# A change to a kernel

A Trainium2 kernel in Tile. Each change is traced through the code before it is run; then its result is given, and at the end why.

## The inputs

From the reference program:

~~~python
D_MODEL = 2048
BATCH = 1
SEQ = 512
DEPTH = 1
CHUNK = 64
PLE_DIM = 256
EPS = 1e-6
ATT_HEAD_DIM = 64
ATT_WIDTH = D_MODEL // 2
ATT_HEADS = ATT_WIDTH // ATT_HEAD_DIM
BAND_CHUNKS = 9
MAX_REL_DIST = 256
GLA_HEADS = 4
GLA_WIDTH = D_MODEL // 2
GLA_DV = GLA_WIDTH // GLA_HEADS
GLA_KEY_WIDTH = GLA_WIDTH // 2
GLA_DK = GLA_KEY_WIDTH // GLA_HEADS
GLA_GATE_RANK = 16
GLA_GATE_TAU = 16.0
MIX_WIDTH = ATT_WIDTH + GLA_WIDTH
IN_SPLITS = (ATT_WIDTH, ATT_WIDTH, ATT_WIDTH,
             GLA_KEY_WIDTH, GLA_KEY_WIDTH,
             GLA_WIDTH, GLA_WIDTH,
             GLA_GATE_RANK)
IN_PROJ_WIDTH = sum(IN_SPLITS)
D_FF = 5632
CONV_WIDTH = 3
kernel_name = "hybrid_chunked_attn_gla_convffn_ple"
_drawn_inputs = setup_inputs
def setup_inputs(seed: int = 0) -> dict:
    key = jax.random.key(seed)
    ks = jax.random.split(key, 20)
    f32 = jnp.float32
    def nrm(k, shape, scale):
        return jax.random.normal(k, shape, f32) * scale
    def gain(k, shape):
        return 1.0 + 0.05 * jax.random.normal(k, shape, f32)
    return {
        "x": nrm(ks[0], (BATCH, SEQ, D_MODEL), 1.0),
        "p": nrm(ks[1], (DEPTH, BATCH, SEQ, PLE_DIM), 1.0),
        "norm_mix_w": gain(ks[2], (DEPTH, D_MODEL)),
        "w_in": nrm(ks[3], (DEPTH, D_MODEL, IN_PROJ_WIDTH), D_MODEL ** -0.5),
        "att_rel_bias": nrm(ks[4], (DEPTH, ATT_HEADS, 2 * MAX_REL_DIST + 1), 0.3),
        "w_gla_gate_up": nrm(ks[5], (DEPTH, GLA_GATE_RANK, GLA_KEY_WIDTH), GLA_GATE_RANK ** -0.5),
        "b_gla_gate": nrm(ks[6], (DEPTH, GLA_KEY_WIDTH), 0.5),
        "gla_norm_w": gain(ks[7], (DEPTH, GLA_DV)),
        "w_out": nrm(ks[8], (DEPTH, MIX_WIDTH, D_MODEL), MIX_WIDTH ** -0.5),
        "norm_ffn_w": gain(ks[9], (DEPTH, D_MODEL)),
        "w_ffn_up": nrm(ks[10], (DEPTH, D_MODEL, 2 * D_FF), D_MODEL ** -0.5),
        "w_ffn_conv": nrm(ks[11], (DEPTH, CONV_WIDTH, 2 * D_FF), CONV_WIDTH ** -0.5),
        "b_ffn_conv": nrm(ks[12], (DEPTH, 2 * D_FF), 0.02),
        "w_ffn_down": nrm(ks[13], (DEPTH, D_FF, D_MODEL), D_FF ** -0.5),
        "norm_ple_w": gain(ks[14], (DEPTH, D_MODEL)),
        "w_ple_gate": nrm(ks[15], (DEPTH, D_MODEL, D_MODEL), D_MODEL ** -0.5),
        "w_ple_proj": nrm(ks[16], (DEPTH, PLE_DIM, D_MODEL), PLE_DIM ** -0.5),
        "final_norm_w": gain(ks[17], (D_MODEL,)),
    }
def setup_inputs(seed=0):
    import zlib
    import numpy as np
    out = dict(_drawn_inputs(seed))
    spreads = {}
    factors = {'gla_norm_w': 2.707, 'b_ffn_conv': 4.21, 'norm_ple_w': 21.289, 'att_rel_bias': 3.219}
    for name, (base, spread) in spreads.items():
        noise = np.random.default_rng([zlib.crc32(name.encode()), seed]).standard_normal(out[name].shape)
        drawn = base * np.exp(spread * noise) if base else spread * noise
        out[name] = __import__('jax').numpy.asarray(drawn.astype(out[name].dtype))
    for name, factor in factors.items():
        out[name] = (out[name] * factor).astype(out[name].dtype)
    return out
~~~

## The kernel

This version passes the check below. Parts that the changes do not touch are left out, as marked.

~~~python
from contextlib import ExitStack
import concourse.bass as bass
import concourse.tile as tile
from concourse import mybir
from concourse.masks import make_identity
from concourse._compat import with_exitstack
F32 = mybir.dt.float32
F32R = mybir.dt.float32r
I32 = mybir.dt.int32
AF = mybir.ActivationFunctionType
ALU = mybir.AluOpType
P = 128
T = 512
D = 2048
KD = D // P
CHUNK = 64
NCH = T // CHUNK
TT = T // P
# ... lines 19 to 38 stand in the diff
    nc.gpsimd.memset(ones, 1.0)
    epst = cp.tile([P, 1], F32, name="epst")
    nc.gpsimd.memset(epst, EPS)
    warm = cp.tile([P, 1], F32, name="warm")
    nc.scalar.activation(warm, ones[:, 0:1], AF.Copy)
    pw = pa.tile([P, T], F32, tag="aux", name="pw")
    for _ in range(11):
        nc.tensor.matmul(pw[:, :P], ones, ones, start=True, stop=True)
# ... lines 47 to 62 stand in the diff
                between()
            c = slice(i * w, (i + 1) * w)
            nc.sync.dma_start(raw[:, c], src[:, c])
            nc.scalar.activation(hi[:, c], raw[:, c], AF.Copy)
            nc.vector.tensor_tensor(lo[:, c], raw[:, c], hi[:, c].bitcast(F32), ALU.subtract)
        return hi, lo
    def mm3(po, whi, wlo, act, start, stop):
        nc.tensor.matmul(po, whi, act[:, 0, :], start=start, stop=False)
        nc.tensor.matmul(po, whi, act[:, 1, :], start=False, stop=False)
        nc.tensor.matmul(po, wlo, act[:, 0, :], start=False, stop=stop)
    def proj(po, srcs, acts, name, order=None):
        nk = len(acts)
        order = list(order or range(nk))
        per = 8
        tiles = {}
        for i, kt in enumerate(order):
            h = kt // per
            if h not in tiles:
                tiles[h] = srcs[h] if isinstance(srcs[h], tuple) else wtile(srcs[h], f"{name}_{h}")
            hi, lo = tiles[h]
            o = (kt % per) * P
            mm3(po, hi[:, o:o + P], lo[:, o:o + P], acts[kt], i == 0, i == nk - 1)
    def split(dst, src):
        nc.scalar.activation(dst[:, 0, :], src, AF.Copy)
        nc.vector.tensor_tensor(dst[:, 1, :], src, dst[:, 0, :].bitcast(F32), ALU.subtract)
    def split_scaled(dst, src, col):
        nc.scalar.activation(dst[:, 0, :], src, AF.Copy, scale=col)
        nc.vector.scalar_tensor_tensor(dst[:, 1, :], src, col, dst[:, 0, :].bitcast(F32), ALU.mult, ALU.subtract)
    def sq_acc(src, first, cl=slice(0, T)):
        if first:
            nc.scalar.activation(acc[:, cl], src, AF.Square)
        else:
            s = tp.tile([P, T], F32, tag="sq", name="sq")[:, cl]
            nc.scalar.activation(s, src, AF.Square)
            nc.vector.tensor_tensor(acc[:, cl], acc[:, cl], s, ALU.add)
    def rstd_tok(parts, n, dst):
# ... lines 99 to 111 left out
        nc.vector.scalar_tensor_tensor(dst, t, 1.5, y, ALU.add, ALU.mult)
    def rstd_bc(rt):
        nt = rt.shape[1]
        dg = tp.tile([P, T], F32, tag="dg", name="dg", bufs=1)
        for t in range(nt):
            nc.vector.tensor_scalar(dg[:, t * P:(t + 1) * P], ident, rt[:, t:t + 1], None, ALU.mult)
        pb = psum_aux("pb")[:, :nt * P]
        nc.tensor.matmul(pb, ones, dg[:, :nt * P], start=True, stop=True)
        return pb
    def rstd_wide(sumsq, n, dst):
        c = sumsq.shape[1]
        ms = psum_aux("msw")[:, :c]
        nc.tensor.matmul(ms, ones, sumsq, start=True, stop=True)
        nc.scalar.activation(dst, ms, AF.Ln, scale=1.0 / n, bias=epst)
        a = tp.tile([P, T], F32, tag="nwa", name="nwa", bufs=1)[:, :c]
        t = tp.tile([P, T], F32, tag="dg", name="nwt", bufs=1)[:, :c]
        nc.vector.tensor_scalar(a, ms, 1.0 / n, EPS, ALU.mult, ALU.add)
        nc.scalar.activation(dst, dst, AF.Exp, scale=-0.5)
        nc.vector.tensor_tensor(t, dst, dst, ALU.mult)
        nc.vector.scalar_tensor_tensor(t, t, -0.5, a, ALU.mult, ALU.mult)
# ... lines 132 to 139 stand in the diff
    gnw = cols[:, 4 * KD + 4:4 * KD + 6]
    h1 = []
    def load_input(kt):
        if kt == 0:
            nc.sync.dma_start(cols, A["cols"])
        xt = xslot(kt, f"x0_{kt}")
        nc.sync.dma_start(xt, A["x"][kt])
        h = slot(kt, f"h1_{kt}")
        split_scaled(h, xt, nmix[:, kt:kt + 1])
        h1.append(h)
        return xt
    def vproj(src, V, start=False):
        for c in range(2):
            ps = [psum_mm(f"v{c}_{t}") for t in range(TT)]
            for kp in range(KD // 2):
                first = start and c == 0
                xs = []
                if first and kp > 0:
                    xs.append(load_input(2 * kp))
                hi, lo = wtile(src[c, kp], f"wv{c}_{kp}", 2 if first and kp < 2 else 1,
# ... lines 160 to 166 left out
                for j in range(2):
                    kt = 2 * kp + j
                    wh = hi[:, j * T:(j + 1) * T]
                    wl = lo[:, j * T:(j + 1) * T]
                    for t in range(TT):
                        sl = slice(t * P, (t + 1) * P)
                        nc.tensor.matmul(ps[t], h1[kt][:, 0, sl], wh, start=kt == 0, stop=False)
                        nc.tensor.matmul(ps[t], h1[kt][:, 0, sl], wl, start=False, stop=False)
                        nc.tensor.matmul(ps[t], h1[kt][:, 1, sl], wh, start=False, stop=kt == KD - 1)
            for t in range(TT):
                nc.scalar.activation(V[:, t, c * T:(c + 1) * T], ps[t], AF.Copy, scale=rtok[:, t:t + 1])
    def first_stats():
        rstd_tok([acc], D, rtok)
        nc.scalar.activation(rb, rstd_bc(rtok), AF.Copy)
    onorm = []
    def gate_block(j):
        pr = psum_mm("pr")
        proj(pr, [A["w_blk"][24 + j, i] for i in range(2)], h1, f"wr{j}")
        r = tp.tile([P, T], F32, tag="sq", name="r")
        nc.vector.tensor_tensor(r, pr, rb, ALU.mult)
# ... lines 187 to 195 stand in the diff
            causal = gp.tile([P, P], I32, name="causal")
            nc.gpsimd.memset(causal, 1)
            nc.gpsimd.affine_select(causal, causal, pattern=[[1, P]], compare_op=ALU.is_ge, fill=0, base=0, channel_multiplier=-1)
            attn_t = []
            for i in range(2):
                t = gp.tile([P, T], F32, name=f"attnT{i}")
                nc.gpsimd.memset(t, 0.0)
                attn_t.append(t)
            V = vp.tile([P, TT, 1024], F32, tag="V", name="Vg")
# ... lines 205 to 213 stand in the diff
            nc.scalar.activation(g3[:, :, 0:16], gl3, AF.Copy)
            nc.vector.tensor_tensor(g3[:, :, 16:32], gl3, g3[:, :, 0:16].bitcast(F32), ALU.subtract)
            plr = psum_mm("plr")
            for kt in range(KD):
                w = glh[:, kt * 32:kt * 32 + P]
                nc.tensor.matmul(plr, w, h1[kt][:, 0, :], start=kt == 0, stop=False)
                nc.tensor.matmul(plr, w, h1[kt][:, 1, :], start=False, stop=kt == KD - 1)
            lr = gp.tile([P, T], F32, name="lr")[0:32]
            nc.vector.tensor_tensor(lr, plr[0:32, :], rb[0:32, :], ALU.mult)
            def gt(name, tag, bufs=1, cols=T):
                return gp.tile([P, cols], F32, tag=tag, name=name, bufs=bufs)
            def gla_proj(hd):
                pz = psum_aux("pz")
# ... lines 227 to 229 left out
                nc.scalar.activation(e, pz, AF.Abs, bias=b)
                nc.scalar.activation(e, e, AF.Exp, scale=-1.0)
                nc.scalar.activation(e, e, AF.Ln, bias=1.0)
# ... lines 233 to 238 left out
                last = cs3[:, :, CHUNK - 1:CHUNK]
# ... lines 240 to 270 left out
            def gla_core(hd, eb, en, dd, dec2):
# ... lines 272 to 290 left out
                at = attn_t[hd % 2]
# ... lines 292 to 295 left out
                for t in range(TT - 1):
                    pu = psum_aux("pu")[:, 0:256]
# ... lines 298 to 306 left out
                for vb in range(2):
                    po = psum_aux("po")
                    for t in range(TT):
                        sl = slice(t * P, (t + 1) * P)
                        c0 = hd * 256 + vb * P
# ... lines 312 to 316 left out
                    if vb == 0:
                        nc.scalar.activation(s2, ov, AF.Square)
                    else:
                        s3 = tp.tile([P, T], F32, tag="sq", name="s3")
                        nc.scalar.activation(s3, ov, AF.Square)
                        nc.vector.tensor_tensor(s2, s2, s3, ALU.add)
                    o.append(ov)
                rg = gt("rg", "rg")
                rstd_wide(s2, 256, rg)
                for vb in range(2):
                    nc.vector.scalar_tensor_tensor(o[vb], o[vb], gnw[:, vb:vb + 1], rg, ALU.mult, ALU.mult)
                    onorm.append(o[vb])
            st = gla_proj(0)
            for hd in range(1, 4):
                nxt = gla_proj(hd)
                gla_core(hd - 1, *st)
                st = nxt
            gate_block(0)
            gate_block(1)
            gla_core(3, *st)
# ... lines 337 to 343 stand in the diff
                qf = ap.tile([P, T], F32, tag="qkf", name="qf")
                nc.vector.scalar_tensor_tensor(qf, pq, 0.125, rb, ALU.mult, ALU.mult)
                Q = [ap.tile([P, T], F32R, tag=f"Q{s}", name=f"Q{s}") for s in range(2)]
                for s in range(2):
                    a, z = s * 64, 64 - s * 64
                    nc.scalar.activation(Q[s][a:a + 64], qf[a:a + 64], AF.Copy)
                    nc.vector.tensor_tensor(Q[s][z:z + 64], qf[a:a + 64], Q[s][a:a + 64].bitcast(F32), ALU.subtract)
                return Q
            def att_k(b):
                pk = psum_mm("pka")
                proj(pk, [A["w_blk"][8 + b, i] for i in range(2)], h1, f"wka{b}")
                kf = ap.tile([P, T], F32, tag="qkf", name="kf")
                nc.vector.tensor_tensor(kf, pk, rb, ALU.mult)
                Kh = [ap.tile([P, T], F32R, tag=f"Kh{s}", name=f"Kh{s}") for s in range(2)]
                Kl = [ap.tile([P, T], F32R, tag=f"Kl{s}", name=f"Kl{s}") for s in range(2)]
                for s in range(2):
                    a, z = s * 64, 64 - s * 64
                    nc.scalar.activation(Kh[s][a:a + 64], kf[a:a + 64], AF.Copy)
                    nc.scalar.activation(Kh[s][z:z + 64], kf[a:a + 64], AF.Copy)
# ... lines 363 to 388 left out
            def att_transpose(probs):
                PT = []
                for s in range(2):
                    pt = ap.tile([P, TT, T], F32, tag=f"PT{s}", name=f"PT{s}")
# ... lines 393 to 402 left out
            def att_out(b, PT):
                py = psum_aux("py")
                for kt in range(TT):
                    for s in range(2):
                        c0 = (2 * b + s) * 64
                        nc.tensor.matmul(py[s * 64:(s + 1) * 64, kt * P:T], Va[:, kt, c0:c0 + 64], PT[s][:, kt, kt * P:T],
                                         start=kt == 0, stop=kt == TT - 1)
                y = xslot(b, f"ya{b}")
                nc.vector.tensor_copy(y, py)
                ya.append(y)
            vproj(A["w_v_a"], Va)
            probs = None
            for b in range(9):
# ... lines 416 to 418 left out
                    gate_block(2)
                if b > 0:
                    PT = att_transpose(probs)
                if b < 8:
                    Kh, Kl = att_k(b)
                else:
                    gate_block(3)
                if b > 0:
# ... lines 427 to 583 stand in the diff
    return np.ascontiguousarray(w.reshape(k // 1024, 8, P, m // P, P).transpose(3, 0, 2, 1, 4).reshape(m // P, k // 1024, P, 1024))
def _vblocks(w):
    import numpy as np
    return np.ascontiguousarray(w.reshape(KD // 2, 2, P, 2, T).transpose(3, 0, 2, 1, 4).reshape(2, KD // 2, P, 1024))
def _layout(x, p, norm_mix_w, w_in, att_rel_bias, w_gla_gate_up, b_gla_gate, gla_norm_w,
            w_out, norm_ffn_w, w_ffn_up, w_ffn_conv, b_ffn_conv, w_ffn_down,
            norm_ple_w, w_ple_gate, w_ple_proj, final_norm_w):
    import numpy as np
    c = np.ascontiguousarray
    cols = lambda v: c(v.reshape(-1, P).T)
    wi = w_in[0]
    a = {
        "x": c(x[0].T).reshape(KD, P, T),
        "p": c(p[0, 0].T).reshape(2, P, T),
# ... lines 598 to 600 left out
        "w_blk": _blocks(np.concatenate([wi[:, 0:2048], wi[:, 3072:4096], wi[:, 5120:6144]], axis=1)),
        "w_v_a": _vblocks(wi[:, 2048:3072]),
        "w_v_g": _vblocks(wi[:, 4096:5120]),
        "w_gate": c(wi[:, 6144:6160].reshape(KD, P, 16).transpose(1, 0, 2).reshape(P, KD * 16)),
        "w_out": _blocks(w_out[0]),
        "w_up": _blocks(w_ffn_up[0]),
        "conv": c(np.concatenate([w_ffn_conv[0], b_ffn_conv[0][None]], axis=0).reshape(4, 2 * FB, P).transpose(2, 1, 0)),
        "w_ple_gate": _blocks(w_ple_gate[0]),
# ... lines 609 to 618 stand in the diff
def kernel(**inputs):
    import numpy as np
    import concourse.bacc as bacc
    from concourse.bass_utils import run_bass_kernel_spmd
    arrays = _layout(**{k: np.asarray(v) for k, v in inputs.items()})
    nc = bacc.Bacc("TRN2", target_bir_lowering=False, num_devices=1)
    A = {}
    for n, a in arrays.items():
        A[n] = nc.dram_tensor("in_" + n, a.shape, mybir.dt.from_np(a.dtype), kind="ExternalInput").ap()
    out = nc.dram_tensor("out_0", (KD, P, T), F32, kind="ExternalOutput").ap()
    with tile.TileContext(nc) as tc:
        encoder_block(tc, A, out)
    r = run_bass_kernel_spmd(nc, [{"in_" + n: a for n, a in arrays.items()}], core_ids=[0])
    y = r.results[0]["out_0"]
    return np.ascontiguousarray(y.reshape(D, T).T).reshape(1, T, D)
~~~

## The check

Each version is built for the chip and then run in the instruction-level simulator with its race detector on. The run must end, and the outputs must be finite and agree with the reference within bounds. A version can fail by a data race, a semaphore race, a deadlock, NaN or inf, wrong values, a read of memory that it has not written, or a refusal by the build. The simulator fills memory that was never written with NaN and refuses most reads of bytes that still belong to an earlier tile. Tile gives a tile its slot at its first write; tiles of one tag take their slots in the order in which the code first writes them, while other ready work may be reordered; a deadlock over slots is found when the kernel is built.

## Change 1, to the kernel above

~~~diff
--- before.py
+++ after.py
@@ -19,20 +19,33 @@
 EPS = 1e-6
 DFF = 5632
 FB = DFF // P
-GROUPS = (4, 8, 8, 8, 8, 8)
+CHUNKS = (16, 14, 14)
 TAU = 16.0
 NEG = -1.0e30
+OPS = ("R11", "R21", "R22", "N1", "T3", "N2", "T4")
+PRODUCTS = {"P1": ("L11", "R11", "A"), "P2": ("L12", "R21", "B"), "P6": ("S2", "N2", "A"), "P5": ("S1", "N1", "C"),
+            "P7": ("S3", "T3", "A"), "P3": ("S4", "R22", "C"), "P4": ("L22", "T4", "A")}
+PLAIN = ("P1", "P2", "P6", "P5", "P7", "P3", "P4")
+LATE_B = ("P1", "P3", "P6", "P5", "P7", "P2", "P4")
+HALVES = ("P1", "P2", "P6", "P7", "P4", "P5", "P3")
+RINGS = {"wr": ("r0", "r1", "r2"), "wh": ("h0", "h1", "h2"), "wl": ("l0", "l1", "l2"), "u": ("u0", "u1"),
+         "c": ("c0", "c1"), "x": ("x0", "x1")}
+PAIR_TAGS = ("r3", "r4", "r5", "r6", "r7", "u0", "u1", "c0")
+LATE = ("c1", "x0", "x1")
+RAW = ("L11", "L12", "S1", "S2", "S3", "S4", "L22")
 @with_exitstack
 def encoder_block(ctx: ExitStack, tc: tile.TileContext, A, out):
     nc = tc.nc
     PSUM = bass.MemoryType.PSUM
     cp = ctx.enter_context(tc.tile_pool(name="const", bufs=1))
-    hp = ctx.enter_context(tc.tile_pool(name="h", bufs=1))
-    xp = ctx.enter_context(tc.tile_pool(name="x", bufs=1))
-    wp = ctx.enter_context(tc.tile_pool(name="w", bufs=3))
     tp = ctx.enter_context(tc.tile_pool(name="tmp", bufs=2))
-    pm = ctx.enter_context(tc.tile_pool(name="pm", bufs=4, space=PSUM))
-    pa = ctx.enter_context(tc.tile_pool(name="pa", bufs=4, space=PSUM))
+    pg = ctx.enter_context(tc.tile_pool(name="pages", bufs=1))
+    dp = ctx.enter_context(tc.tile_pool(name="dram", bufs=1, space=bass.MemoryType.DRAM))
+    hctx = ExitStack()
+    hp = hctx.enter_context(tc.tile_pool(name="h", bufs=1))
+    pctx = ExitStack()
+    pm = pctx.enter_context(tc.tile_pool(name="pm", bufs=4, space=PSUM))
+    pa = pctx.enter_context(tc.tile_pool(name="pa", bufs=4, space=PSUM))
     ident = cp.tile([P, P], F32, name="ident")
     make_identity(nc, ident)
     ones = cp.tile([P, P], F32, name="ones")
@@ -47,16 +60,26 @@
     acc = cp.tile([P, T], F32, name="acc")
     rb = cp.tile([P, T], F32, name="rb")
     rtok = cp.tile([P, TT], F32, name="rtok")
+    cw = cp.tile([P, 2 * FB, 4], F32, name="cw")
+    counts = {}
+    def page(ring, name, dt=F32, shape=(P, 1024)):
+        tags = RINGS[ring]
+        i = counts.get(ring, 0)
+        counts[ring] = i + 1
+        tag = tags[i % len(tags)]
+        return page_pool(tag).tile(list(shape), dt, tag=tag, name=name)
+    late = []
+    def page_pool(tag):
+        return late[0] if tag in LATE else pg
+    aux = [lambda name: pa.tile([P, T], F32, tag="aux", name=name)]
     def psum_mm(name):
         return pm.tile([P, T], F32, tag="mm", name=name)
     def psum_aux(name):
-        return pa.tile([P, T], F32, tag="aux", name=name)
-    def wtile(src, name, parts=1, between=None, dst=None):
+        return aux[0](name)
+    def wtile(src, name, parts=1, between=None):
         n = src.shape[1]
-        raw = wp.tile([P, 1024], F32, tag="wr", name=name + "_r")
-        if dst is None:
-            dst = [wp.tile([P, 1024], F32R, tag=t, name=name + t) for t in ("wh", "wl")]
-        hi, lo = dst
+        raw = page("wr", name + "_r")
+        hi, lo = page("wh", name + "_h", F32R), page("wl", name + "_l", F32R)
         w = n // parts
         for i in range(parts):
             if i and between is not None:
@@ -132,8 +155,9 @@
         nc.vector.scalar_tensor_tensor(dst, t, 1.5, dst, ALU.add, ALU.mult)
     def slot(i, name, dt=F32R):
         return hp.tile([P, 2, T], dt, tag=f"h{i}", name=name)
+    pairs = [pg.tile([P, 2, T], F32, tag=t, name=f"pair_{t}") for t in PAIR_TAGS]
     def xslot(i, name):
-        return xp.tile([P, T], F32, tag=f"x{i}", name=name)
+        return pairs[i % 8][:, i // 8, :]
     cols = cp.tile([P, 4 * KD + 6], F32, name="cols")
     nmix, nffn, nple, nfin = (cols[:, i * KD:(i + 1) * KD] for i in range(4))
     bgate = cols[:, 4 * KD:4 * KD + 4]
@@ -187,9 +211,9 @@
         nc.scalar.activation(r, r, AF.Silu)
         nc.vector.tensor_tensor(onorm[j], onorm[j], r, ALU.mult)
     with ExitStack() as mix:
-        vp = mix.enter_context(tc.tile_pool(name="v", bufs=1))
+        vp = mix.enter_context(tc.tile_pool(name="v", bufs=1, side="right"))
         with ExitStack() as gctx:
-            gp = gctx.enter_context(tc.tile_pool(name="gla", bufs=1))
+            gp = gctx.enter_context(tc.tile_pool(name="gla", bufs=1, side="right"))
             reset = gp.tile([P, T], F32, name="reset")
             nc.gpsimd.memset(reset, 1.0)
             nc.gpsimd.memset(reset.rearrange("p (c j) -> p c j", j=CHUNK)[:, :, 0:1], 0.0)
@@ -205,9 +229,9 @@
             vproj(A["w_v_g"], V, True)
             up2 = gp.tile([P, T], F32, name="up2")[0:32]
             nc.sync.dma_start(up2, A["gate_up"])
-            gl = wp.tile([P, 1024], F32, tag="wr", name="wgate_r")
+            gl = page("wr", "wgate_r")
             nc.sync.dma_start(gl[:, :256], A["w_gate"])
-            glh = wp.tile([P, 1024], F32R, tag="wh", name="glh")
+            glh = page("wh", "glh", F32R)
             nc.scalar.activation(glh[:, KD * 32:KD * 32 + 96], attn_t[0][:, 0:96], AF.Copy)
             gl3 = gl[:, :256].rearrange("p (k r) -> p k r", r=16)
             g3 = glh[:, :KD * 32].rearrange("p (k r) -> p k r", r=32)
@@ -337,7 +361,7 @@
         Va = vp.tile([P, TT, 1024], F32, tag="V", name="Va")
         ya = []
         with ExitStack() as actx:
-            ap = actx.enter_context(tc.tile_pool(name="att", bufs=1))
+            ap = actx.enter_context(tc.tile_pool(name="att", bufs=1, side="right"))
             def att_q(b):
                 pq = psum_mm("pqa")
                 proj(pq, [A["w_blk"][b, i] for i in range(2)], h1, f"wqa{b}")
@@ -427,157 +451,401 @@
                     att_out(b - 1, PT)
                 if b < 8:
                     probs = att_probs(b, Q, Kh, Kl)
-    fp = ctx.enter_context(tc.tile_pool(name="ffn", bufs=1))
-    def gslot(j, name, dt=F32R):
-        return fp.tile([P, 2, T], dt, tag=f"g{j}", name=name)
-    ymix = []
-    for b in range(8):
-        g = gslot(b, f"ya_s{b}")
-        split(g, ya[b])
-        ymix.append(g)
+    late.append(ctx.enter_context(tc.tile_pool(name="late", bufs=1, side="right", reuse_waits="tile")))
+    xa = ctx.enter_context(tc.tile_pool(name="xa", bufs=1, side="right", reuse_waits="tile"))
+    def scratch(name, shape):
+        return dp.tile(list(shape), F32, name=name)
+    def operand_scratch(name, kb):
+        n = (min(4, kb), kb - 4)
+        return {(op, g): dp.tile([P, n[g] * 256], F32, name=f"{name}_{op}{g}") for op in OPS for g in range(2)}
+    def store_operand(xd, op, k, src):
+        c = k % 4 * 256
+        nc.sync.dma_start(xd[op, k // 4][:, c:c + 256], src)
+    def store_pair(xd, k, a, b, parts=None):
+        t = page("x", "tp").rearrange("p (o t) -> p o t", o=4)
+        a0, a1, b0, b1 = a[:, 0:256], a[:, 256:512], b[:, 0:256], b[:, 256:512]
+        store_operand(xd, "R11", k, a0)
+        store_operand(xd, "R21", k, b0)
+        store_operand(xd, "R22", k, b1)
+        nc.vector.tensor_tensor(t[:, 0, :], a0, a1, ALU.subtract)
+        store_operand(xd, "N1", k, t[:, 0, :])
+        nc.vector.tensor_tensor(t[:, 1, :], b1, a1, ALU.subtract)
+        store_operand(xd, "T3", k, t[:, 1, :])
+        nc.vector.scalar_tensor_tensor(t[:, 2, :], t[:, 0, :], -1.0, b1, ALU.mult, ALU.subtract)
+        store_operand(xd, "N2", k, t[:, 2, :])
+        nc.vector.scalar_tensor_tensor(t[:, 3, :], t[:, 2, :], -1.0, b0, ALU.mult, ALU.subtract)
+        store_operand(xd, "T4", k, t[:, 3, :])
+    mixd = operand_scratch("mix", 8)
+    def mix_pair(b):
+        store_pair(mixd, b, pairs[b][:, 0, :], pairs[b][:, 1, :])
+    for b in range(4):
+        mix_pair(b)
     for j in range(4, 8):
         gate_block(j)
-    for j in range(8):
-        h = slot(j, f"yg_s{j}")
-        split(h, onorm[j])
-        ymix.append(h)
-    xr = []
-    for kt in range(KD):
-        t = xslot(kt, f"x1_{kt}")
-        nc.sync.dma_start(t, A["x"][kt])
-        xr.append(t)
-    h2 = []
-    for m in range(KD):
-        po = psum_mm("pout")
-        order = None if m < KD - 1 else list(range(8, 16)) + list(range(8))
-        proj(po, [A["w_out"][m, i] for i in range(2)], ymix, f"wo{m}", order)
-        nc.vector.tensor_tensor(xr[m], po, xr[m], ALU.add)
-        h = slot((m + 8) % KD, f"h2_{m}")
-        split_scaled(h, xr[m], nffn[:, m:m + 1])
-        sq_acc(xr[m], m == 0)
-        h2.append(h)
-    cw = fp.tile([P, 2 * FB, 4], F32, name="cw")
+        mix_pair(j)
+    hctx.close()
+    xb = ctx.enter_context(tc.tile_pool(name="xb", bufs=1, reuse_waits="tile"))
+    X_TAGS = [(op, g) for op in ("R11", "R21", "N2", "N1", "T3", "R22", "T4") for g in range(2)]
+    def xtile(op, g, name, dt=F32R):
+        pool = xa if X_TAGS.index((op, g)) < 6 else xb
+        return pool.tile([P, 2, 1024], dt, tag=f"{op}{g}", name=name)
     nc.sync.dma_start(cw, A["conv"])
-    upad = []
-    for s in range(2):
-        for i in range(2):
-            u = fp.tile([P, T + 2], F32, name=f"u{s}{i}")
-            nc.vector.memset(u[:, 0:2], 0.0)
-            upad.append(u)
-    h3 = [None] * KD
-    f0 = 0
-    for gi, ng in enumerate(GROUPS):
-        g = []
-        for j in range(ng):
-            f = f0 + j
-            conv = []
+    pt = xtile("R22", 1, "pT", F32)[:, 0, :].rearrange("p (k t) -> p k t", k=2)
+    nc.sync.dma_start(pt, A["p"].rearrange("k p t -> p k t"))
+    ps_ = xtile("T4", 1, "ps").rearrange("p h (k t) -> p k h t", k=2)
+    for k in range(2):
+        split(ps_[:, k], pt[:, k, :])
+    ppd = scratch("ppd", (8, 2, P, T))
+    for m4 in range(4):
+        hi, lo = wtile(A["w_ple_proj"][m4], f"wpp{m4}")
+        for i in range(0, 4, 2):
+            o = xtile(("R22", "T4")[i // 2], 0, "pp", F32)[:, 0, :].rearrange("p (s t) -> p s t", s=2)
             for s in range(2):
-                blk = s * FB + f
-                pu = psum_mm("pup")
-                proj(pu, [A["w_up"][blk, i] for i in range(2)], h2, f"wu{blk}")
-                if f == 0 and s == 0:
-                    rstd_wide(acc, D, rb)
-                u = upad[2 * s + f % 2]
-                nc.vector.tensor_tensor(u[:, 2:], pu, rb, ALU.mult)
-                c = fp.tile([P, T], F32, tag=f"c{s}", name=f"c{s}", bufs=2)
-                nc.scalar.activation(c, u[:, 2:], AF.Identity, scale=cw[:, blk, 2:3], bias=cw[:, blk, 3:4])
-                nc.vector.scalar_tensor_tensor(c, u[:, 1:T + 1], cw[:, blk, 1:2], c, ALU.mult, ALU.add)
-                nc.vector.scalar_tensor_tensor(c, u[:, 0:T], cw[:, blk, 0:1], c, ALU.mult, ALU.add)
-                conv.append(c)
-            nc.scalar.activation(conv[0], conv[0], AF.Gelu_apprx_tanh)
-            nc.vector.tensor_tensor(conv[1], conv[0], conv[1], ALU.mult)
-            gs = gslot(j, f"g{gi}_{j}")
-            split(gs, conv[1])
-            g.append(gs)
-        last = gi == len(GROUPS) - 1
-        for m in range(KD):
-            po = psum_mm("pdn")
-            proj(po, [A[f"w_dn{gi}"][m]], g, f"wd{gi}_{m}")
-            nc.vector.tensor_tensor(xr[m], po, xr[m], ALU.add)
-            if last:
-                h = slot(m, f"h3_{m}")
-                split_scaled(h, xr[m], nple[:, m:m + 1])
-                sq_acc(xr[m], m == 0)
-                h3[m] = h
-        f0 += ng
-    ps_ = []
-    for k in range(2):
-        t = fp.tile([P, T], F32, tag="r", name="pT", bufs=2)
-        nc.sync.dma_start(t, A["p"][k])
-        s = gslot(k, f"pT{k}")
-        split(s, t)
-        ps_.append(s)
-    def ple_mm(m, cl, proj_w, gate_w):
-        n = cl.stop - cl.start
-        pp = psum_aux("pp")[:, :n]
-        for k in range(2):
-            c0 = ((m % 4) * 2 + k) * P
-            mm3(pp, proj_w[0][:, c0:c0 + P], proj_w[1][:, c0:c0 + P], ps_[k][:, :, cl], k == 0, k == 1)
-        pg = psum_mm("pg")[:, :n]
-        proj(pg, gate_w, [h[:, :, cl] for h in h3], f"wpg{m}")
-        return pp, pg
-    def ple_add(m, cl, pp, pg):
-        n = cl.stop - cl.start
-        s = fp.tile([P, T], F32, tag="c0", name="sg", bufs=2)[:, :n]
-        nc.vector.tensor_tensor(s, pg, rb[:, cl], ALU.mult)
-        nc.scalar.activation(s, s, AF.Sigmoid)
-        nc.vector.tensor_tensor(s, pp, s, ALU.mult)
-        nc.vector.tensor_tensor(xr[m][:, cl], xr[m][:, cl], s, ALU.add)
-    def gate_src(m):
-        return [A["w_ple_gate"][m, i] for i in range(2)]
-    full = slice(0, T)
-    lo_half, hi_half = slice(0, T // 2), slice(T // 2, T)
-    for m in range(KD - 2):
-        if m % 4 == 0:
-            dst = None
-            if m == KD - 4:
-                dst = [gslot(6 + i, f"wpp_{i}").rearrange("p a t -> p (a t)") for i in range(2)]
-            pw_ = wtile(A["w_ple_proj"][m // 4], f"wpp{m}", dst=dst)
-        pp, pg = ple_mm(m, full, pw_, gate_src(m))
-        if m == 0:
+                m = 4 * m4 + i + s
+                pp = psum_mm("pp")
+                for k in range(2):
+                    c0 = ((i + s) * 2 + k) * P
+                    mm3(pp, hi[:, c0:c0 + P], lo[:, c0:c0 + P], ps_[:, k], k == 0, k == 1)
+                nc.scalar.activation(o[:, s, :], pp, AF.Copy)
+                nc.sync.dma_start(ppd[m % 8, m // 8], o[:, s, :])
+    pctx.close()
+    pp_ = ctx.enter_context(tc.tile_pool(name="banks", bufs=1, space=PSUM, reuse_waits="tile"))
+    nbank = [0]
+    def aux_bank(name):
+        nbank[0] += 1
+        return pp_.tile([P, T], F32, tag=f"b{6 + nbank[0] % 2}", name=name)
+    aux[0] = aux_bank
+    class Stage:
+        def __init__(self, name, units, kb, xd, weights, after, first=PLAIN, last=PLAIN, begin=None):
+            self.name, self.kb, self.xd, self.weights, self.after = name, kb, xd, weights, after
+            self.begin = begin or (lambda u: None)
+            self.chained = first is LATE_B
+            self.n = (4, kb - 4)
+            self.x = {}
+            self.units = [Unit(self, u, first if i == 0 else last if i == len(units) - 1 else PLAIN)
+                          for i, u in enumerate(units)]
+            self.units[-1].last = True
+            self.units[0].first = True
+        def prepare(self, op, g):
+            w = self.n[g] * 256
+            t = xtile(op, g, f"{self.name}_{op}{g}")
+            self.x[op, g] = t
+            raw = t[:, 1, :w]
+            nc.sync.dma_start(raw.bitcast(F32), self.xd[op, g])
+            nc.scalar.activation(t[:, 0, :w], raw.bitcast(F32), AF.Copy)
+            nc.vector.tensor_tensor(raw, raw.bitcast(F32), t[:, 0, :w].bitcast(F32), ALU.subtract)
+    class Unit:
+        def __init__(self, stage, u, order):
+            self.stage, self.u, self.order = stage, u, order
+            self.first = self.last = False
+            self.w = {}
+            self.uses = dict(L11=2, L12=2, S1=2, S2=2, S3=1, S4=1, L22=1)
+            self.seen = set()
+            self.banks = {}
+    def base(unit):
+        return 7 * unit.index
+    def raw_page(unit, name):
+        s = base(unit) + RAW.index(name)
+        t = pg.tile([P, 1024], F32, tag=f"r{s % 8}", name=name.lower())
+        unit.w[name] = t
+        return t
+    def load(s):
+        i, j = divmod(s, 7)
+        if i >= len(units):
+            return
+        unit, name = units[i], RAW[j]
+        n = unit.stage.kb * P
+        src = lambda q: unit.stage.weights(unit.u, q)
+        if name in ("L11", "L12", "L22"):
+            nc.sync.dma_start(raw_page(unit, name)[:, :n], src(name))
+        elif name in ("S1", "S3"):
+            t = raw_page(unit, name)[:, :n]
+            nc.sync.dma_start(t, src("L21"))
+            nc.gpsimd.dma_start(t, src("L22" if name == "S1" else "L11"), accum_op=ALU.add)
+    def used(unit, name):
+        unit.uses[name] -= 1
+        if unit.uses[name] == 0:
+            load(base(unit) + RAW.index(name) + 8)
+    def ensure(unit, name):
+        if name not in ("S2", "S4") or name in unit.w:
+            return
+        p, q = {"S2": ("S1", "L11"), "S4": ("S2", "L12")}[name]
+        ensure(unit, p)
+        n = unit.stage.kb * P
+        t = raw_page(unit, name)
+        nc.vector.tensor_tensor(t[:, :n], unit.w[p][:, :n], unit.w[q][:, :n], ALU.add)
+        used(unit, p)
+        used(unit, q)
+    def prep(i):
+        if i >= len(steps):
+            return
+        unit, prod = steps[i]
+        name = PRODUCTS[prod][0]
+        n = unit.stage.kb * P
+        ensure(unit, name)
+        raw = unit.w[name]
+        hi, lo = page("wh", "wh", F32R), page("wl", "wl", F32R)
+        nc.scalar.activation(hi[:, :n], raw[:, :n], AF.Copy)
+        nc.vector.tensor_tensor(lo[:, :n], raw[:, :n], hi[:, :n].bitcast(F32), ALU.subtract)
+        unit.w[prod] = hi, lo
+        used(unit, name)
+        if i + 1 < len(steps):
+            nxt, np_ = steps[i + 1]
+            ensure(nxt, PRODUCTS[np_][0])
+    def bank(unit, name):
+        if name not in unit.banks:
+            if name == "D":
+                unit.banks[name] = aux_bank("accD")
+            else:
+                tag = "ABC".index(name) + 3 * (unit.index % 2)
+                unit.banks[name] = pp_.tile([P, T], F32, tag=f"b{tag}", name="acc" + name)
+            return unit.banks[name], True
+        return unit.banks[name], False
+    def product(unit, prod):
+        _, op, b = PRODUCTS[prod]
+        if prod == "P3" and "P5" not in unit.seen:
+            b = "D"
+        unit.seen.add(prod)
+        t, fresh = bank(unit, b)
+        t = t[:, 0:256]
+        hi, lo = unit.w[prod]
+        st = unit.stage
+        kb = st.kb
+        for k in range(kb):
+            x = st.x[op, k // 4]
+            c = slice(k % 4 * 256, k % 4 * 256 + 256)
+            w = slice(k * P, k * P + P)
+            end = k == kb - 1
+            kw = {} if fresh else {"skip_group_check": True}
+            nc.tensor.matmul(t, hi[:, w], x[:, 0, c], start=fresh and k == 0, stop=False, **kw)
+            nc.tensor.matmul(t, hi[:, w], x[:, 1, c], start=False, stop=False, **kw)
+            nc.tensor.matmul(t, lo[:, w], x[:, 0, c], start=False, stop=end, **kw)
+        if not hasattr(unit, "o"):
+            unit.o = page("u", "u").rearrange("p (s t) -> p s t", s=2)
+            unit.have = set()
+        q = {"P1": [("C11", 1)], "P2": [("C11", 1)], "P6": [("C12", 1)], "P5": [("C22", -1)],
+             "P7": [("C22", -1)], "P3": [("C12", 1)], "P4": [("C21", -1)]}[prod]
+        if prod == "P5" and "P3" in unit.seen:
+            q = q + [("C12", 1)]
+        for quarter, sign in q:
+            s, h = int(quarter[1]) - 1, int(quarter[2]) - 1
+            dst = unit.o[:, s, 256 * h:256 * h + 256]
+            if quarter not in unit.have:
+                unit.have.add(quarter)
+                nc.scalar.activation(dst, t, AF.Copy, scale=float(sign))
+            else:
+                nc.vector.tensor_tensor(dst, dst, t, ALU.add if sign > 0 else ALU.subtract)
+    x_in = A["x"].rearrange("(s m) p t -> m p s t", s=2)
+    streams = [x_in] + [scratch(f"x{i}d", (8, P, 2, T)) for i in range(1, 4)]
+    h2d, h3d = operand_scratch("h2", 8), operand_scratch("h3", 8)
+    gd = [operand_scratch(f"g{i}", n // 2) for i, n in enumerate(CHUNKS)]
+    x3d = scratch("x3d", (8, P, 2, T))
+    def load_x(src, unit):
+        unit.xs = page("c", "xs").rearrange("p (s t) -> p s t", s=2)
+        nc.sync.dma_start(unit.xs, src[unit.u])
+    def squares(t, first):
+        for s in range(2):
+            sq_acc(t[:, s, :], first and s == 0)
+    def residual(dst, unit):
+        nc.vector.tensor_tensor(unit.xs, unit.o, unit.xs, ALU.add)
+        nc.sync.dma_start(dst[unit.u], unit.xs)
+    def normed(xd, col, unit):
+        m = unit.u
+        for s in range(2):
+            nc.scalar.activation(unit.o[:, s, :], unit.xs[:, s, :], AF.Copy, scale=col[:, m + 8 * s:m + 8 * s + 1])
+        store_pair(xd, m, unit.o[:, 0, :], unit.o[:, 1, :])
+    def residual_quarters(dst, xd, col, unit):
+        m = unit.u
+        t = page("x", "tp").rearrange("p (o t) -> p o t", o=4)
+        for s, h, op in ((0, 0, "R11"), (1, 1, "R22"), (0, 1, None), (1, 0, "R21")):
+            c = slice(256 * h, 256 * h + 256)
+            nc.vector.tensor_tensor(unit.xs[:, s, c], unit.o[:, s, c], unit.xs[:, s, c], ALU.add)
+            nc.scalar.activation(unit.o[:, s, c], unit.xs[:, s, c], AF.Copy, scale=col[:, m + 8 * s:m + 8 * s + 1])
+            if op:
+                store_operand(xd, op, m, unit.o[:, s, c])
+            a0, a1, b0, b1 = (unit.o[:, i // 2, 256 * (i % 2):256 * (i % 2) + 256] for i in range(4))
+            if (s, h) == (0, 1):
+                nc.vector.tensor_tensor(t[:, 0, :], a0, a1, ALU.subtract)
+                store_operand(xd, "N1", m, t[:, 0, :])
+                nc.vector.scalar_tensor_tensor(t[:, 2, :], t[:, 0, :], -1.0, b1, ALU.mult, ALU.subtract)
+                store_operand(xd, "N2", m, t[:, 2, :])
+                nc.vector.tensor_tensor(t[:, 1, :], b1, a1, ALU.subtract)
+                store_operand(xd, "T3", m, t[:, 1, :])
+            if (s, h) == (1, 0):
+                nc.vector.scalar_tensor_tensor(t[:, 3, :], t[:, 2, :], -1.0, b0, ALU.mult, ALU.subtract)
+                store_operand(xd, "T4", m, t[:, 3, :])
+        nc.sync.dma_start(dst[m], unit.xs)
+    def after_norm(src_dst, xd, col):
+        def after(unit):
+            first = unit.first
+            if unit.last:
+                return [lambda: residual_quarters(src_dst, xd, col, unit), lambda: squares(unit.xs, first)], True
+            return [None, lambda: residual(src_dst, unit), lambda: squares(unit.xs, first),
+                    lambda: normed(xd, col, unit)], False
+        return after
+    def after_add(dst):
+        def after(unit):
+            return [None, lambda: residual(dst, unit)], False
+        return after
+    rb2 = rb[:, None, :].broadcast_to([P, 2, T])
+    held = {}
+    def after_up(unit):
+        f, c = unit.u, None
+        tasks = []
+        def scale():
+            if unit.first:
+                rstd_wide(acc, D, rb)
+            nc.vector.tensor_tensor(unit.o, unit.o, rb2, ALU.mult)
+            unit.c = page("c", "cv").rearrange("p (s t) -> p s t", s=2)
+        def tap(s, j):
+            blk = s * FB + f
+            u, c = unit.o[:, s, :], unit.c[:, s, :]
+            if j == 2:
+                nc.scalar.activation(c, u, AF.Identity, scale=cw[:, blk, 2:3], bias=cw[:, blk, 3:4])
+            else:
+                d = 2 - j
+                nc.vector.scalar_tensor_tensor(c[:, d:], u[:, :T - d], cw[:, blk, j:j + 1], c[:, d:], ALU.mult, ALU.add)
+        def gate():
+            nc.scalar.activation(unit.c[:, 0, :], unit.c[:, 0, :], AF.Gelu_apprx_tanh)
+            g = unit.c[:, 1, :]
+            nc.vector.tensor_tensor(g, unit.c[:, 0, :], g, ALU.mult)
+            ci, k, second = unit.slot
+            if not second:
+                held[0] = g
+            else:
+                store_pair(gd[ci], k, held[0], g)
+        tasks.append(scale)
+        for s in range(2):
+            tasks.append(lambda s=s: [tap(s, 2), tap(s, 1), tap(s, 0)])
+        tasks.append(gate)
+        return tasks, False
+    def begin_gate(unit):
+        load_x(streams[3], unit)
+        unit.pp = page("x", "ppl").rearrange("p (s t) -> p s t", s=2)
+        nc.sync.dma_start(unit.pp, ppd[unit.u].rearrange("s p t -> p s t"))
+    def gated(unit, c=slice(0, T)):
+        o, w = unit.o[:, :, c], c.stop - c.start
+        if unit.first:
             rstd_wide(acc, D, rb)
-        ple_add(m, full, pp, pg)
-        sq_acc(xr[m], m == 0)
-    kept = []
-    for m in (KD - 2, KD - 1):
-        tiles = []
-        for i in range(2):
-            dst = None
-            if m == KD - 2:
-                dst = [gslot(2 + 2 * i + j, f"wpg_{i}{j}").rearrange("p a t -> p (a t)") for j in range(2)]
-            tiles.append(wtile(A["w_ple_gate"][m, i], f"wpg{m}_{i}", dst=dst))
-        kept.append(tiles)
-        ple_add(m, lo_half, *ple_mm(m, lo_half, pw_, tiles))
-        sq_acc(xr[m][:, lo_half], False, lo_half)
-    def rms_tokens(parts, name):
+        nc.vector.tensor_tensor(o, o, rb[:, None, c].broadcast_to([P, 2, w]), ALU.mult)
+        nc.scalar.activation(o, o, AF.Sigmoid)
+        nc.vector.tensor_tensor(o, o, unit.pp[:, :, c], ALU.mult)
+        nc.vector.tensor_tensor(unit.xs[:, :, c], unit.xs[:, :, c], o, ALU.add)
+        for s in range(2):
+            sq_acc(unit.xs[:, s, c], unit.first and s == 0, c)
+    def after_gate(unit):
+        def finished():
+            gated(unit)
+            nc.sync.dma_start(x3d[unit.u], unit.xs)
+        return [None, finished], False
+    blk2 = lambda w: lambda m, q: w[m + 8 * (q[1] == "2"), int(q[2]) - 1]
+    stages = [Stage("wo", list(range(8)), 8, mixd, blk2(A["w_out"]), after_norm(streams[1], h2d, nffn),
+                    begin=lambda u: load_x(streams[0], u))]
+    order, f0, slots = [], 0, {}
+    for ci, n in enumerate(CHUNKS):
+        for k in range(n // 2):
+            for second in range(2):
+                f = f0 + k + second * n // 2
+                order.append(f)
+                slots[f] = (ci, k, second)
+        f0 += n
+    stages.append(Stage("up", order, 8, h2d, lambda f, q: A["w_up"][f + FB * (q[1] == "2"), int(q[2]) - 1], after_up,
+                        first=LATE_B))
+    for u in stages[1].units:
+        u.slot = slots[u.u]
+    mids = streams[1:3] + [scratch("x2d_", (8, P, 2, T)), streams[3]]
+    for ci, n in enumerate(CHUNKS):
+        stages.append(Stage(f"dn{ci}", list(range(8)), n // 2, gd[ci], blk2(A[f"w_dn{ci}"]),
+                            after_add(mids[ci + 1]) if ci < 2 else after_norm(streams[3], h3d, nple),
+                            begin=lambda u, s=mids[ci]: load_x(s, u)))
+    stages.append(Stage("pg", list(range(8)), 8, h3d, blk2(A["w_ple_gate"]), after_gate, first=LATE_B, last=HALVES,
+                        begin=begin_gate))
+    units = [u for st in stages for u in st.units]
+    steps = []
+    for i, u in enumerate(units):
+        u.index = i
+        steps += [(u, p) for p in u.order]
+    for s in range(8):
+        load(s)
+    for op in [PRODUCTS[p][1] for p in stages[0].units[0].order]:
+        for g in range(2):
+            stages[0].prepare(op, g)
+    prep(0)
+    prep(1)
+    pending = []
+    x3 = {}
+    def rms_tokens(parts):
         rt = tp.tile([P, TT], F32, tag="rt", name="rt")[:, :2]
         rstd_tok(parts, D, rt)
-        pb = rstd_bc(rt)
-        rf = fp.tile([P, T], F32, tag="r", name=name, bufs=2)[:, :T // 2]
-        nc.scalar.activation(rf, pb, AF.Copy)
-        return pb, rf
-    def finish(cl, pb, rf, slots):
-        for m4 in range(4):
-            o = slots(m4)
-            for i in range(4):
-                m = 4 * m4 + i
-                if i == 3:
-                    nc.gpsimd.tensor_scalar(xr[m][:, cl], xr[m][:, cl], nfin[:, m:m + 1], None, ALU.mult)
-                    nc.gpsimd.tensor_tensor(o[:, i, :], xr[m][:, cl], rf, ALU.mult)
-                else:
-                    nc.vector.scalar_tensor_tensor(o[:, i, :], xr[m][:, cl], nfin[:, m:m + 1], pb, ALU.mult, ALU.mult)
-                if i % 2 == 1:
-                    nc.sync.dma_start(out[m - 1:m + 1, :, cl].rearrange("m p t -> p m t"), o[:, i - 1:i + 1, :])
-    pb0, rf0 = rms_tokens([acc[:, lo_half]], "rf0")
-    ple_add(KD - 2, hi_half, *ple_mm(KD - 2, hi_half, pw_, kept[0]))
-    sq_acc(xr[KD - 2][:, hi_half], False, hi_half)
-    ple_add(KD - 1, hi_half, *ple_mm(KD - 1, hi_half, pw_, kept[1]))
-    sq = tp.tile([P, T], F32, tag="sq", name="sq")[:, hi_half]
-    nc.scalar.activation(sq, xr[KD - 1][:, hi_half], AF.Square)
-    pb1, rf1 = rms_tokens([acc[:, hi_half], sq], "rf1")
-    finish(lo_half, rf0, rf0,
-           lambda m4: wp.tile([P, 1024], F32, tag="wr", name=f"out{m4}").rearrange("p (b t) -> p b t", t=T // 2))
-    finish(hi_half, pb1, rf1, lambda m4: gslot(2 + m4, f"fin{m4}", F32).rearrange("p a (b t) -> p (a b) t", t=T // 2))
+        return rstd_bc(rt)
+    def reload(i):
+        t = xtile(("R11", "R21")[i // 2], i % 2, "x3", F32)
+        for j in range(2):
+            m = 2 * i + j
+            if m < 7:
+                x3[m] = t[:, j, :].rearrange("p (s t) -> p s t", s=2)
+                nc.sync.dma_start(x3[m], x3d[m])
+    out2 = out.rearrange("(s m) p t -> m p s t", s=2)
+    def finish(c, pb):
+        for m in range(8):
+            t = x3[m]
+            for s in range(2):
+                b = m + 8 * s
+                nc.vector.scalar_tensor_tensor(t[:, s, c], t[:, s, c], nfin[:, b:b + 1], pb, ALU.mult, ALU.mult)
+            nc.sync.dma_start(out2[m][:, :, c], t[:, :, c])
+    for i, (unit, prod) in enumerate(steps):
+        j = i % 7
+        st = unit.stage
+        if j == 0 and not unit.first:
+            st.begin(unit)
+        prep(i + 2)
+        final = unit is units[-1]
+        si = stages.index(st)
+        if (unit.last or unit.first) and si + unit.last < len(stages):
+            nxt = stages[si + 1] if unit.last else st
+            if (unit.last and si + 1 < len(stages)) or (unit.first and si > 0):
+                at = j if unit.last else 7 + j
+                done = {PRODUCTS[p][1]: n for n, p in enumerate(stages[stages.index(nxt) - 1].units[-1].order)}
+                for n, p in enumerate(nxt.units[0].order):
+                    op = PRODUCTS[p][1]
+                    for g in range(2):
+                        if nxt.chained:
+                            when = max(done[op] + 1, n + 1 if g == 0 else 6 + max(n, 1))
+                        else:
+                            when = max(done[op] + 1, 2 * n + 1 if n < 3 else n + 4)
+                        if when == at and (op, g) not in nxt.x:
+                            nxt.prepare(op, g)
+        product(unit, prod)
+        if pending:
+            left = 7 - j
+            for _ in range(-(-len(pending) // left)):
+                task = pending.pop(0)
+                if task:
+                    task()
+        if j == 6 and unit.first:
+            st.begin(unit)
+        if final and prod in ("P1", "P2"):
+            for n in range(2):
+                reload(2 * (prod == "P2") + n)
+        if final and prod == "P4":
+            lo_half = slice(0, 256)
+            gated(unit, lo_half)
+            x3[unit.u] = unit.xs
+            pb0 = rms_tokens([acc[:, lo_half]])
+        if j == 6 and not final:
+            tasks, now = st.after(unit)
+            assert not pending
+            if now:
+                for t in tasks:
+                    if t:
+                        t()
+            else:
+                pending = list(tasks)
+    hi_half = slice(256, T)
+    gated(unit, hi_half)
+    pb1 = rms_tokens([acc[:, hi_half]])
+    finish(lo_half, pb0)
+    finish(hi_half, pb1)
 def _blocks(w):
     import numpy as np
     k, m = w.shape
@@ -609,10 +877,10 @@
         "w_ple_proj": c(w_ple_proj[0].reshape(2, P, 4, 4, P).transpose(2, 1, 3, 0, 4).reshape(4, P, 1024)),
     }
     f0 = 0
-    for gi, ng in enumerate(GROUPS):
-        wd = w_ffn_down[0][f0 * P:(f0 + ng) * P]
-        a[f"w_dn{gi}"] = c(wd.reshape(ng, P, KD, P).transpose(2, 1, 0, 3).reshape(KD, P, ng * P))
-        f0 += ng
+    for ci, n in enumerate(CHUNKS):
+        wd = w_ffn_down[0][f0 * P:(f0 + n) * P]
+        a[f"w_dn{ci}"] = c(wd.reshape(2, n // 2, P, KD, P).transpose(3, 0, 2, 1, 4).reshape(KD, 2, P, n // 2 * P))
+        f0 += n
     pos = np.arange(P)[:, None] + (T - P) - np.arange(T)[None, :]
     a["bias"] = c(att_rel_bias[0][:, np.clip(pos, -256, 256) + 256])
     return a
~~~

### Trace

1. Hunks in order.
 - Constants: `GROUPS` becomes `CHUNKS`; the tables `OPS`, `PRODUCTS`, `RINGS`, `PAIR_TAGS` are new.
 - Pools: `w` and `x` give way to `pages` (17 tags of 4 KiB); a DRAM pool `dp` with `bufs=1` appears; `h` and the PSUM pools can be closed early.
 - `wtile` draws from page rings, and `xslot` indexes `pairs`.
 - `v`, `gla` and `att` move to the right side.
 - After the mixer, a Winograd-style scheme with DRAM scratch, operand tiles `xa`/`xb`, eight PSUM tags and raw weight tags r0–r7 replaces the direct projections.
 - `_layout` reblocks `w_dn`.

2. Algebra. `S2 = S1+L11`, `S4 = S2+L12`, `N1 = a0-a1`, `N2 = -N1-b1`, `T4 = -N2-b0`. Does this match Winograd's form? With the upper half of L negated, the standard products become -P1, -P2, -P3, P4, -P5, -P6, -P7. Then C11 = P1+P2, C12 = P1+P6+P5+P3, C22 = -(P1+P6+P7+P5), C21 = -(P1+P6+P7+P4). Bank A holds P1, then +P6, +P7, +P4; bank C holds P5, then +P3. The `q` table reads each at the right moment. In `LATE_B`, P3 goes to bank D, and P5 adds itself to C12 by `q = q + [("C12", 1)]`. In `HALVES`, C11 and C21 are complete at P4. The algebra holds.

3. PSUM. `start=fresh and k == 0` is set once per bank, and later products accumulate on the same columns 0:256. Tags b0–b5 alternate by unit and b6/b7 serve the auxiliaries, so there are eight banks. The Trainium skill's PSUM page allows a synchronised read within an accumulation group, and Tile orders the readers. No fault.

4. Raw ring. Tag is `s % 8` and `s = 7*index + j`. For unit 1, S2 is s=10 on r2, after unit 0's S1 (s=2). S1's last use is P5's prep, index 3, and S2 of unit 1 is written at prep 8 while prep 7 looks on to its next step at the latest. S4 (s=12) follows S3 (s=4), used at P7's prep. Loads are issued by `used(...)` when the predecessor reaches zero: L11 to L12, L12 to S1, S2 to S3, S4 to L22, L22 to L11 two units on. At the `up` boundary, S2 is needed at prep 7u; S1 was loaded when L12 ran out at the preceding prep 4. The use counts (2,2,2,2,1,1,1) match. No wait cycle here.

5. Operand tiles. For `up` with `LATE_B`, `when` for g=1 is at least 7, after `residual_quarters` has stored k=7; the wanted product n comes at 7+n, while `6+max(n,1)` is 7 for n=0 and 6+n after that. For plain stages P4 has `when` 10, against need at 13. Each op's previous reader is passed by `done[op] + 1`. The 14-block chunks give n=(4,3) and widths 1024 and 768, as `prepare` uses.

6. Space in the later part: pages 17×4096=69632, xa 6×8192=49152, xb 8×8192=65536, late 12288; together 196608. `const` is about 6.9 KiB: 512+512+2048+2048+1408+280 and small tiles. `tmp` shows sq 4096, dg 2048, nwa 2048 and small ones, about 8.3 KB. That comes near 211800 B against about 208 KiB. It fits by about 1 KiB on the printed tiles; the body of `rstd_tok` is left out.

7. Legality. `gpsimd.dma_start(..., accum_op=ALU.add)` is a software-generated DMA, which the skill's DMA page requires for accumulation; both sides are F32. GpSimd touches no PSUM. `prepare` subtracts in place over an identical pattern, so the overlap warning about shifted operands does not apply.

8. DRAM tiles. They come from `dp`, `bufs=1`, by `return dp.tile(list(shape), F32, name=name)` with no tag. What identifies the slot? The old code keeps both `attnT0` and `attnT1` live from one variable `t` with `bufs=1`, so an explicit name must act as the tag there. Which names occur? `[scratch(f"x{i}d", (8, P, 2, T)) for i in range(1, 4)]` makes x1d, x2d and x3d. Then `x3d = scratch("x3d", (8, P, 2, T))` asks for x3d again. The fresh mid buffer, by contrast, is `"x2d_"`. So `streams[3]` and the variable `x3d` share one tag with one slot.

9. Are their lives disjoint? `streams[3]` is `mids[3]`, written by `residual` in the last `dn2` stage. It is read by `load_x(streams[3], unit)` in `begin_gate` for all eight `pg` units. The second tile is first written by `nc.sync.dma_start(x3d[unit.u], unit.xs)` in `finished`, which for unit 0 runs as a pending task in unit 1. Units 2 to 7 still have to load from `streams[3]`. The lives overlap.

10. Can the scheduler lift those loads ahead of the store? The load for unit 2 writes `page("c", "xs")`. Ring c has two tags, so unit 2 takes unit 0's tag. Unit 0's `xs` is released only after its last reader, which is the store into the new x3d. That store needs the x3d slot, which is released only after all readers of `streams[3]`, unit 2's load included. So store 0 waits for load 2, which waits for the page that store 0 frees. Reordering does not break this cycle. No addresses need to clash for it; the tag's single slot is enough.

11. Remaining places. `reload` reads x3d[6] after `finished` of unit 6: at j=0 None is popped, at j=1 the store, then P2's reload of m=4..6. `held[0]` stays in a c page until the next `gate`, one page later. `ppd` is written for m%8, m//8 and read by unit. `w_dn` reshaped to (KD, 2, P, n/2·P) agrees with `blk2`. `mix_pair` needs `onorm[b]` in `pairs[b][:, 1, :]`; the line creating `ov` is left out.

12. Weighing. Arithmetic, banks and raw pages close. The one fault found is the reused scratch name x3d: under tag sharing it gives a slot cycle on every schedule, found when the kernel is built. What remains open is whether a name without a tag is really shared in a DRAM pool, which the `attnT` tiles suggest but do not prove. A deadlock is forecast.

Verdict before the run: it deadlocks (chance of passing: 35 in 100).

### Result

The version passed the check. It also gave the right result on a Trainium2 chip.

## Why change 1 passed

A near version deadlocked:

~~~text
DeadlockException: Deadlock detected!
Tile cv_18017 (needed by I-18056, InstActivation from kernel.py::703) is waiting for a slot of tag 'c0' of pool 'pages' (bufs=1); all of that tag's slots are held by cv_17750.
Tile dn1_R110_19655 (needed by I-19656, InstDMACopy from kernel.py::533) is waiting for a slot of tag 'R110' of pool 'xa' (bufs=1); all of that tag's slots are held by dn0_R110_17755.
Tile dn1_R111_19659 (needed by I-19660, InstDMACopy from kernel.py::533) is waiting for a slot of tag 'R111' of pool 'xa' (bufs=1); all of that tag's slots are held by dn0_R111_17759.
[cut]
~~~

From that version to this one (the hunks that bear on the fault; 5 others are left out):

~~~diff
--- before.py
+++ after.py
@@ -796,5 +797,5 @@
         j = i % 7
         st = unit.stage
-        if j == 0:
+        if j == 0 and not unit.first:
             st.begin(unit)
         prep(i + 2)
@@ -816,5 +820,9 @@
             left = 7 - j
             for _ in range(-(-len(pending) // left)):
-                pending.pop(0)()
+                task = pending.pop(0)
+                if task:
+                    task()
+        if j == 6 and unit.first:
+            st.begin(unit)
         if final and prod in ("P1", "P2"):
             for n in range(2):
~~~

The risky place is the two-page ring `"c": ("c0", "c1")` where `up` hands over to `dn0`. `held[0] = g` keeps the first block of a pair live until the second block's `gate` calls `store_pair`, so the second `cv` must get the other page.

`wo` takes 8 pages. `up` takes 44, so the last pair's first `cv` is page 50, `c0`. The last `up` unit's `scale` task runs after `product` in step j=0 of `dn0`'s first unit.

In the near version `begin` ran earlier in that step. `xs` became page 51 (`c1`) and the last `cv` page 52 (`c0`), which the held `cv` occupied. The held page is freed only by the `gate` that needs the new one. The message names this pair: `cv_18017`, wanted by an InstActivation (the first write in `tap`), waits for `c0`, held by `cv_17750`. The `dn1` waits are likely downstream.

Here `if j == 0 and not unit.first:` and `if j == 6 and unit.first:` put the last `cv` on `c1`. The four pending tasks run at j=0 to 3, so `gate` has read the held page before `xs` asks for `c0`.

The rule is in the code (one slot per tag, two tags in ring `c`); the message confirms it. The simulator pass is matched by the reported chip result.

The trace in hindsight. Step 8 went wrong in its end: "share one tag with one slot". The `attnT0`/`attnT1` tiles show only that two different names may live together. They do not show that equal names share a slot. Steps 9 and 10 reason correctly from that premise, and the cycle would follow, so the pass indicates that the two `x3d` tiles do not share one. The printed code does not state how an untagged `dp.tile` is keyed, a gap step 12 admits, yet the forecast rested on it.

Step 11 reached the ring that mattered: "`held[0]` stays in a c page until the next `gate`, one page later". It did not count pages across the `up`/`dn0` boundary, where `begin` could take that page. Numbering pages 50, 51 and 52 and reading `if j == 6 and unit.first:` would have closed it.

In step 6, `const` as itemised is 6808 bytes, about 6.65 KiB rather than 6.9. The fit still stands on the printed tiles.

To carry over. When a short tag ring is shared by consecutive stages and one tile is held over for its pair, number the pages in code order across the stage boundary and check that no new claim comes between the held tile and its partner. Do not treat equal tile names in a DRAM pool as a shared slot unless the printed code or a message shows it.
